# A change to a kernel

A Trainium2 kernel in Tile for eight cores. Each change is traced through the code before it is run; then its result is given, and at the end why.

## The reference

~~~python
import jax, jax.numpy as jnp
from jax import lax
import numpy as np
D_MODEL = 1024
BATCH = 1
SEQ = 1024
DEPTH = 1
CHUNK = 64
MIX_WIDTH = D_MODEL
CONV_WIDTH = MIX_WIDTH // 2
RET_WIDTH = MIX_WIDTH - CONV_WIDTH
RET_HEADS = 4
RET_HEAD_DIM = RET_WIDTH // RET_HEADS
CONV_KERNEL = 31
D_FF = 4 * D_MODEL
ROPE_BASE = 10000.0
EPS = 1e-6
IN_WIDTH = 2 * CONV_WIDTH + 4 * RET_WIDTH
kernel_name = "hybrid_conv_retention_encoder"
def rms_norm(x, g):
    xf = x.astype(jnp.float32)
    y = xf * lax.rsqrt(jnp.mean(xf * xf, axis=-1, keepdims=True) + EPS)
    return (y * g.astype(jnp.float32)).astype(x.dtype)
def layer_norm(x, g, b):
    xf = x.astype(jnp.float32)
    mu = jnp.mean(xf, axis=-1, keepdims=True)
    var = jnp.mean(jnp.square(xf - mu), axis=-1, keepdims=True)
    y = (xf - mu) * lax.rsqrt(var + EPS)
    return (y * g.astype(jnp.float32) + b.astype(jnp.float32)).astype(x.dtype)
def conv_group(u, w_dw, b_dw, ln_g, ln_b):
    a, gate = jnp.split(u, 2, axis=-1)
    h = a * jax.nn.sigmoid(gate)
    h = lax.conv_general_dilated(
        h, w_dw[:, None, :], window_strides=(1,),
        padding=[(CONV_KERNEL - 1, 0)],
        dimension_numbers=("NWC", "WIO", "NWC"),
        feature_group_count=CONV_WIDTH) + b_dw
    h = layer_norm(h, ln_g, ln_b)
    return jax.nn.silu(h)
def rotary(x, cos, sin):
    x1, x2 = jnp.split(x, 2, axis=-1)
    c = cos[None, :, None, :]
    s = sin[None, :, None, :]
    return jnp.concatenate([x1 * c - x2 * s, x1 * s + x2 * c], axis=-1)
def chunk_retention(q, k, v):
    b, s, h, d = q.shape
    n = s // CHUNK
    dt = q.dtype
    q = q.reshape(b, n, CHUNK, h, d)
    k = k.reshape(b, n, CHUNK, h, d)
    v = v.reshape(b, n, CHUNK, h, d)
    log_gamma = jnp.log(1.0 - jnp.exp2(-5.0 - jnp.arange(h, dtype=jnp.float32)))
    idx = jnp.arange(CHUNK, dtype=jnp.float32)
    dist = jnp.abs(idx[:, None] - idx[None, :])
    d_intra = jnp.exp(log_gamma[:, None, None] * dist[None]).astype(dt)
    w_key = jnp.exp(log_gamma[:, None] * (CHUNK - 1 - idx)[None]).astype(dt)
    w_qry = jnp.exp(log_gamma[:, None] * (idx + 1.0)[None]).astype(dt)
    g_chunk = jnp.exp(log_gamma * CHUNK).astype(dt)[None, :, None, None]
    scores = jnp.einsum("bnihd,bnjhd->bnhij", q, k) * d_intra
    o_intra = jnp.einsum("bnhij,bnjhe->bnihe", scores, v)
    kv = jnp.einsum("bnjhd,hj,bnjhe->nbhde", k, w_key, v)
    def step(state, kv_c):
        return state * g_chunk + kv_c, state
    _, s_prev = lax.scan(step, jnp.zeros((b, h, d, d), dt), kv)
    o_inter = jnp.einsum("bnihd,hi,nbhde->bnihe", q, w_qry, s_prev)
    return (o_intra + o_inter).reshape(b, s, h, d)
def retention_group(q, k, v, g, norm_g, cos, sin):
    b, s, _ = q.shape
    q = rotary(q.reshape(b, s, RET_HEADS, RET_HEAD_DIM), cos, sin)
    k = rotary(k.reshape(b, s, RET_HEADS, RET_HEAD_DIM), cos, sin) * (RET_HEAD_DIM ** -0.5)
    v = v.reshape(b, s, RET_HEADS, RET_HEAD_DIM)
    o = chunk_retention(q, k, v)
    o = rms_norm(o, norm_g.reshape(RET_HEADS, RET_HEAD_DIM))
    return o.reshape(b, s, RET_WIDTH) * jax.nn.silu(g)
def setup_float32(seed: int = 0) -> dict:
    key = jax.random.key(0)
    ks = jax.random.split(key, 16)
    f32 = jnp.float32
    nrm = lambda k, shape, scale: jax.random.normal(k, shape, f32) * scale
    return {
        "x": nrm(ks[0], (BATCH, SEQ, D_MODEL), 1.0),
        "norm1_g": 1.0 + nrm(ks[1], (DEPTH, D_MODEL), 0.02),
        "w_in": nrm(ks[2], (DEPTH, D_MODEL, IN_WIDTH), D_MODEL ** -0.5),
        "conv_w": nrm(ks[3], (DEPTH, CONV_KERNEL, CONV_WIDTH), CONV_KERNEL ** -0.5),
        "conv_b": nrm(ks[4], (DEPTH, CONV_WIDTH), 0.02),
        "conv_ln_g": 1.0 + nrm(ks[5], (DEPTH, CONV_WIDTH), 0.02),
        "conv_ln_b": nrm(ks[6], (DEPTH, CONV_WIDTH), 0.02),
        "ret_norm_g": 1.0 + nrm(ks[7], (DEPTH, RET_WIDTH), 0.02),
        "w_out": nrm(ks[8], (DEPTH, MIX_WIDTH, D_MODEL), MIX_WIDTH ** -0.5),
        "norm2_g": 1.0 + nrm(ks[9], (DEPTH, D_MODEL), 0.02),
        "w_ff1": nrm(ks[10], (DEPTH, D_MODEL, D_FF), D_MODEL ** -0.5),
        "w_ff2": nrm(ks[11], (DEPTH, D_FF, D_MODEL), D_FF ** -0.5),
        "final_g": 1.0 + nrm(ks[12], (D_MODEL,), 0.02),
    }
def reference_float32(x, norm1_g, w_in, conv_w, conv_b, conv_ln_g, conv_ln_b, ret_norm_g,
              w_out, norm2_g, w_ff1, w_ff2, final_g):
    s = x.shape[1]
    pos = jnp.arange(s, dtype=jnp.float32)
    inv_freq = ROPE_BASE ** (-jnp.arange(0, RET_HEAD_DIM, 2, dtype=jnp.float32) / RET_HEAD_DIM)
    ang = pos[:, None] * inv_freq[None, :]
    cos = jnp.cos(ang).astype(x.dtype)
    sin = jnp.sin(ang).astype(x.dtype)
    split_at = [2 * CONV_WIDTH + i * RET_WIDTH for i in range(4)]
    for l in range(DEPTH):
        h = rms_norm(x, norm1_g[l])
        u = h @ w_in[l]
        u_conv, q, k, v, g = jnp.split(u, split_at, axis=-1)
        a_out = conv_group(u_conv, conv_w[l], conv_b[l], conv_ln_g[l], conv_ln_b[l])
        b_out = retention_group(q, k, v, g, ret_norm_g[l], cos, sin)
        x = x + jnp.concatenate([a_out, b_out], axis=-1) @ w_out[l]
        h = rms_norm(x, norm2_g[l])
        x = x + jnp.square(jax.nn.relu(h @ w_ff1[l])) @ w_ff2[l]
    return rms_norm(x, final_g)
_first_inputs = setup_float32
def setup_float32(seed=0):
    import zlib
    import numpy as np
    out = dict(_first_inputs(seed))
    spreads = {}
    factors = {'norm1_g': 2.859,
     'conv_b': 15.958,
     'conv_ln_g': 46.488,
     'conv_ln_b': 52.475,
     'ret_norm_g': 20.415,
     'norm2_g': 10.484,
     'final_g': 8.263}
    for name, (base, spread) in spreads.items():
        noise = np.random.default_rng([zlib.crc32(name.encode()), seed]).standard_normal(out[name].shape)
        drawn = base * np.exp(spread * noise) if base else spread * noise
        out[name] = __import__('jax').numpy.asarray(drawn.astype(out[name].dtype))
    for name, factor in factors.items():
        out[name] = (out[name] * factor).astype(out[name].dtype)
    return out
_narrow_inputs = setup_float32
def setup_float32(seed=0):
    out = dict(_narrow_inputs(seed))
    wider = {'conv_ln_g': 4.18, 'conv_ln_b': 3.82, 'ret_norm_g': 3.73, 'final_g': 3.23}
    for name, times in wider.items():
        mean = out[name].mean()
        out[name] = (mean + times * (out[name] - mean)).astype(out[name].dtype)
    return out
_drawn_inputs = setup_float32
def setup_float32(seed=0):
    import zlib
    import numpy as np
    out = dict(_drawn_inputs(seed))
    spreads = {}
    factors = {}
    for name, (base, spread) in spreads.items():
        noise = np.random.default_rng([zlib.crc32(name.encode()), seed]).standard_normal(out[name].shape)
        drawn = base * np.exp(spread * noise) if base else spread * noise
        out[name] = __import__('jax').numpy.asarray(drawn.astype(out[name].dtype))
    for name, factor in factors.items():
        out[name] = (out[name] * factor).astype(out[name].dtype)
    return out
def setup_inputs():
    return {k: jnp.asarray(v).astype(jnp.bfloat16) for k, v in setup_float32(0).items()}
def reference(**inputs):
    out = reference_float32(**{k: v.astype(jnp.float32) for k, v in inputs.items()})
    return jax.tree.map(lambda v: v.astype(jnp.bfloat16), out)
~~~

## The kernel

This version passes the check below. Parts that the changes do not touch are left out, as marked.

~~~python
import numpy as np
import ml_dtypes
import concourse.bass as bass
from concourse import mybir
from concourse.libnrt import (
    get_dma_mask_from_physical,
    logical_to_physical_core_id,
    PhysicalAddress,
)
BF = mybir.dt.bfloat16
F32 = mybir.dt.float32
ALU = mybir.AluOpType
ACTF = mybir.ActivationFunctionType
ENG = mybir.EngineType
EPS = 1e-6
S, D, H, HD = 1024, 1024, 4, 128
NT = 31
P = 128
FF_LOC = 2048
# ... lines 20 to 26 left out
def _tables():
    pos = np.arange(S, dtype=np.float64)
    inv = 10000.0 ** (-np.arange(0, HD, 2, dtype=np.float64) / HD)
    ang = pos[:, None] * inv[None, :]
    lg = np.log(1.0 - np.exp2(-5.0 - np.arange(H, dtype=np.float64)))
    gq = np.exp(lg[None, :] * (pos[:, None] - 512.0))
    gk = np.exp(-lg[None, :] * (pos[:, None] - 512.0)) * HD ** -0.5
    j = np.arange(P)[:, None]
    i = np.arange(P)[None, :]
    ta = np.zeros((8, P, TA))
    tb = np.zeros((8, P, TB))
    for r in range(8):
        par = r % 2
        blocks = (r, r ^ 1)
        heads = (2 * par, 2 * par + 1)
        cs, sn = [], []
        for gt in (gk, gq):
            for b in blocks:
                rows = slice(b * P, (b + 1) * P)
                for h in heads:
                    cs.append(np.cos(ang[rows]) * gt[rows, h : h + 1])
                    sn.append(np.sin(ang[rows]) * gt[rows, h : h + 1])
        dm = []
        for h in heads:
            same = (j // 64) == (i // 64)
            dm.append(np.where(i >= j, 1.0, np.where(same, np.exp(2.0 * lg[h] * (j - i)), 0.0)))
        tb[r] = np.concatenate(cs + sn + dm, axis=1)
        mask = np.zeros((P, 16))
        for s in range(8):
            mask[:, s] = float(s % 2 == par and s // 2 < r // 2)
        mask[0:32, 8] = float(blocks[0] > 0)
        mask[32:64, 8] = float(blocks[1] > 0)
        mask[:, 9] = par
        mask[:, 10] = 1 - par
        own = [2 * par, 2 * par + 1, 2 - 2 * par, 3 - 2 * par]
        order = list(range(8)) + [8 + g * 4 + o for g in range(3) for o in own]
        perm = np.zeros((P, 24))
        for c, o in enumerate(order):
            perm[o, c] = 1.0
        sel = np.zeros((P, 62))
        for a in range(2):
            for t in range(NT):
                sel[t * 4 + 2 * par + a, a * NT + t] = 0.5
        ta[r] = np.concatenate([np.eye(P), np.tile(np.eye(64), (2, 1)), mask, perm, sel], axis=1)
    f = ml_dtypes.bfloat16
    return ta.reshape(8 * P, TA).astype(f), tb.reshape(8 * P, TB).astype(f)
def _peer(arm, rank):
    base = arm.logical - arm.logical % 8
    phys = logical_to_physical_core_id(base + rank, arm.node_id_4, trn_type="TRN2")
    pa = PhysicalAddress.from_phys(phys % 128, node_id=arm.node_id_4)
    mask = get_dma_mask_from_physical(arm.pa.phys, pa.phys)
    return pa, mask
def kernel(tc, ins, outs):
    nc = tc.nc
    out = outs[0]
    V, A, G, T = nc.vector, nc.scalar, nc.gpsimd, nc.tensor
    MUL, ADD, SUB = ALU.mult, ALU.add, ALU.subtract
    groups = [list(range(8))]
    ta_np, tb_np = _tables()
    taba = nc.inline_tensor(ta_np, name="taba")
    tabb = nc.inline_tensor(tb_np, name="tabb")
    pid = nc.partition_id()
    par = pid % 2
    npar = (pid + 1) % 2
    row0 = pid * P
    prow0 = (pid // 2) * 256 + npar * P
    halo0 = ((pid + 7) % 8) * P + 96
    phalo0 = (((pid // 2) * 2 + npar + 7) % 8) * P + 96
    x = ins["x"]
    w_in = ins["w_in"][0]
    def gate(ins_, *after):
        for a in after:
            tc.add_manual_dep(
                ins_.ins,
                a.ins.name,
                mybir.DependencyInfo(mybir.DependencyClass.Sync, mybir.DependencyReason.DATA),
                reason="load after",
            )
    from contextlib import ExitStack
    with ExitStack() as es:
        es.enter_context(nc.allow_low_precision("bf16 matmul operands"))
# ... lines 108 to 120 stand in the diff
        crecv = S_([P, 256], "crecv")
        rrecv = S_([P, 2, P], "rrecv")
        hpar = S_([P, 8, P], "hpar")
        fpar = S_([P, D], "fpar")
        gat = S_([P, 8, D], "gat")
        es.enter_context(
            tc.manual_schedule(engines={ENG.PE, ENG.Activation, ENG.DVE, ENG.SP, ENG.Pool})
        )
        ca = S_([P, TA], "ca")
        cb = S_([P, TB], "cb")
        xo = S_([P, 2, D], "xo")
        xh = S_([64, D], "xh")
        n1r = S_([8, P], "n1r")
        prow = S_([20, P], "prow")
        cbr = S_([1, 256], "cbr")
        cwr = S_([124, P], "cwr")
        wkv = wp.tile([P, 8, 2, 256], BF, name="wkv", tag="wkv")
        wq = wp.tile([P, 8, 256], BF, name="wq")
        wg = wp.tile([P, 8, 256], BF, name="wg")
        wag = wp.tile([P, 8, 2, 256], BF, name="wag", tag="wag")
        wo = wp.tile([P, 8, D], BF, name="wo")
        w1 = wp.tile([P, 8, FF_LOC], BF, name="w1")
        w2 = wp.tile([P, 16, D], BF, name="w2")
        ld = nc.sync.dma_start
        ld(out=xo[:, 0], in_=x[0, bass.ds(row0, P), :])
        nc.scalar.dma_start(out=ca[:], in_=taba[bass.ds(row0, P), :])
        nc.scalar.dma_start(out=n1r[:], in_=ins["norm1_g"].rearrange("o (a c) -> (o a) c", c=P))
        ld(out=xo[:, 1], in_=x[0, bass.ds(prow0, P), :])
        wkv_src = w_in[:, 1536:2560].rearrange("(k p) (t c) -> p k t c", p=P, c=512)
        def wkv_load(hf):
            for t in range(2):
                ld(out=wkv[:, 4 * hf : 4 * hf + 4, t], in_=wkv_src[:, 4 * hf : 4 * hf + 4, t, bass.ds(par * 256, 256)])
        wkv_load(0)
        ld(out=cwr[:], in_=ins["conv_w"].rearrange("o t (a c) -> (o t a) c", c=P))
        wkv_load(1)
        ld(out=xh[0:32], in_=x[0, bass.ds(halo0, 32), :])
        ld(out=xh[32:64], in_=x[0, bass.ds(phalo0, 32), :])
        ld(out=cb[:], in_=tabb[bass.ds(row0, P), :])
        ld(out=wq[:], in_=w_in[:, 1024:1536].rearrange("(k p) c -> p k c", p=P)[:, :, bass.ds(par * 256, 256)])
        wag_src = w_in[:, 0:1024].rearrange("(k p) (t c) -> p k t c", p=P, c=512)
        for t in (1, 0):
            ld(out=wag[:, :, t], in_=wag_src[:, :, t, bass.ds(par * 256, 256)])
        ld(out=wg[:], in_=w_in[:, 2560:3072].rearrange("(k p) c -> p k c", p=P)[:, :, bass.ds(par * 256, 256)])
        for k, (nm, n) in enumerate([("norm2_g", 8), ("conv_ln_g", 4), ("conv_ln_b", 4), ("ret_norm_g", 4)]):
            o = [0, 8, 12, 16][k]
            ld(out=prow[o : o + n, :], in_=ins[nm].rearrange("o (a c) -> (o a) c", c=P))
        ld(out=cbr[:], in_=ins["conv_b"][:, bass.ds(par * 256, 256)])
        cosT = cb[:, 0:512].rearrange("p (h c) -> p h c", c=64)
        sinT = cb[:, 512:1024].rearrange("p (h c) -> p h c", c=64)
        dm = cb[:, 1024:1280].rearrange("p (h c) -> p h c", c=P)
        ident = ca[:, 0:128]
        r64 = ca[:, 128:192]
        msk = ca[:, 192:208]
        perm = ca[0:20, 208:228]
        selw = ca[0:124, 232:294]
        warm = S_([P, 1], "warm", F32)
        V.memset(warm[:], 0.0)
        A.activation(warm[:], warm[:], ACTF.Silu)
        zer = S_([P, 512], "zer")
        V.memset(zer[:], 0.0)
        onesf = S_([P, P], "onesf", F32)
        V.memset(onesf[:], 1.0)
        ones1 = S_([1, P], "ones1")
        V.memset(ones1[:], 1.0)
        mh = S_([P, 4], "mh", F32)
        V.memset(mh[:], -0.5)
        V.memset(gat[:, 0:4], 0.0)
        G.memset(gat[:, 4:8], 0.0)
        def rsq(dst, src, n=1):
            G.tensor_scalar(dst, src, EPS, None, ADD)
            G.tensor_tensor(dst, dst, mh[0 : dst.shape[0], 0:n], ALU.pow)
        def sumsq(junk, src, scale, acc):
            V.scalar_tensor_tensor(junk, src, scale, src, MUL, MUL, accum_out=acc)
        with tc.collective(
            replica_groups=groups,
            shared_outs=[sall[:], crecv[:], rrecv[:], hpar[:], fpar[:], gat[:]],
            sems=7,
        ) as cc:
            s_state, s_c, s_r, s_h, s_f, s_g0, s_g1 = cc.sems
            def to_peer(dst, src, sem):
                for arm in tc.SwitchCoreId(engines=[ENG.Pool], n=128):
                    pa, mask = _peer(arm, (arm.logical % 8) ^ 1)
                    cc.remote_dma(dst, src, remote_sem=sem, pid=pa.pnc, routing_id=pa.rid, dma_engine_mask=mask)
                    cc.wait_inc(sem, mask.bit_count(), acquire=[dst])
            pwm = bank("pwm")
            for _ in range(7):
                T.matmul(pwm[:], zer[:, 0:P], zer[:], start=True, stop=True)
            xg = S_([P, 8, 320], "xg")
            xg4 = xg[:].rearrange("p k (b c) -> p k b c", b=2)
            ss1 = S_([P, 2], "ss1", F32)
            r1 = S_([P, 2], "r1", F32)
            junk = S_([P, D], "junk")
            g1 = S_([P, 8], "g1", F32)
            tp1 = bank("tp1")
            tx = [tbank("tx0"), tbank("tx1")]
            for b in range(2):
                for k in range(8):
                    T.transpose(tx[b][:, k, :], xo[:, b, k * P : (k + 1) * P], ident)
                if b == 0:
                    T.matmul(tp1[:, 0:8], n1r[:], ident[0:8, 0:8], start=True, stop=True)
                    V.tensor_copy(g1[:], tp1[:, 0:8])
                A.activation(junk[:], xo[:, b], ACTF.Square, scale=1.0 / 32, accum_out=ss1[:, b : b + 1])
                for q in range(2):
                    ks = slice(4 * q, 4 * q + 4)
                    if b and q:
                        for k in range(4, 8):
                            A.activation(xg4[:, k, b, 32:160], tx[b][:, k, :], ACTF.Copy, scale=g1[:, k : k + 1])
                    else:
                        V.tensor_tensor(
                            xg4[:, ks, b, 32:160], tx[b][:, ks, :], g1[:, ks].unsqueeze(2).to_broadcast([P, 4, P]), MUL
                        )
            rsq(r1[:], ss1[:], 2)
            mskf = S_([P, 16], "mskf", F32)
            V.tensor_copy(mskf[:], msk)
            T.matmul(tp1[:, 64:126], cwr[:], selw, start=True, stop=True)
            wT = S_([P, 2, NT], "wT")
            V.tensor_copy(wT[:].rearrange("p a t -> p (a t)"), tp1[:, 64:126])
            w64 = S_([P, 2, NT, 64], "w64")
            def w64_build(ct):
                G.tensor_tensor(
                    w64[:, ct],
                    r64.unsqueeze(1).to_broadcast([P, NT, 64]),
                    wT[:, ct].unsqueeze(2).to_broadcast([P, NT, 64]),
                    MUL,
                )
            w64_build(0)
            kq = S_([P, 8, P], "kq")
            rot = S_([P, 8, P], "rot")
            tA = S_([P, 8, P], "tA")
            tB = S_([P, 8, P], "tB")
            vb = S_([P, 4, P], "vb")
            def rotary(sl):
                q4 = kq[:, sl].rearrange("p h (t c) -> p h t c", t=2)
                a4 = tA[:, sl].rearrange("p h (t c) -> p h t c", t=2)
                b4 = tB[:, sl].rearrange("p h (t c) -> p h t c", t=2)
                o4 = rot[:, sl].rearrange("p h (t c) -> p h t c", t=2)
                c3, s3 = cosT[:, sl], sinT[:, sl]
                V.tensor_tensor(a4, q4, c3.unsqueeze(2).to_broadcast([P, 4, 2, 64]), MUL)
                V.tensor_tensor(b4[:, :, 0, :], q4[:, :, 1, :], s3, MUL)
                V.tensor_tensor(b4[:, :, 1, :], q4[:, :, 0, :], s3, MUL)
                V.tensor_tensor(o4[:, :, 0, :], a4[:, :, 0, :], b4[:, :, 0, :], SUB)
                V.tensor_tensor(o4[:, :, 1, :], a4[:, :, 1, :], b4[:, :, 1, :], ADD)
            def flat(ap):
                return ap.rearrange("p a c -> p (a c)")
            for b in range(2):
                pkv = bank("pkv")
                for k in range(8):
                    T.matmul(
                        pkv[:],
                        xg[:, k, b * 160 + 32 : b * 160 + 160],
                        wkv[:, k].rearrange("p t c -> p (t c)"),
                        start=k == 0,
                        stop=k == 7,
                    )
                A.activation(flat(kq[:, 2 * b : 2 * b + 2]), pkv[:, 0:256], ACTF.Copy, scale=r1[:, b : b + 1])
                V.tensor_scalar(flat(vb[:, 2 * b : 2 * b + 2]), pkv[:, 256:512], r1[:, b : b + 1], None, MUL)
            rotary(slice(0, 4))
            th = tbank("th")
            for k in range(8):
                T.transpose(th[:, k, 0:64], xh[:, k * P : (k + 1) * P], ident[0:64, 0:64])
            V.tensor_tensor(
                xg4[:, :, :, 0:32],
                th[:, :, 0:64].rearrange("p k (b c) -> p k b c", b=2),
                g1[:].unsqueeze(2).unsqueeze(3).to_broadcast([P, 8, 2, 32]),
                MUL,
            )
            ssh = S_([64, 1], "ssh", F32)
            A.activation(junk[0:64, :], xh[:], ACTF.Square, scale=1.0 / 32, accum_out=ssh[:])
            rh = S_([64, 1], "rh", F32)
            rsq(rh[:], ssh[:])
            G.tensor_tensor(rh[:], rh[:], mskf[0:64, 8:9], MUL)
            w64_build(1)
            dg = S_([P, 2, P], "dg", F32)
            dgh = S_([64, 64], "dgh", F32)
# ... lines 295 to 313 stand in the diff
                for b in range(2):
                    T.matmul(
                        pT[:, h * P : (h + 1) * P], rot[:, 2 * b + h, :], vb[:, 2 * b + h, :], start=b == 0, stop=b == 1
                    )
            for c in range(4):
                T.matmul(pS[:, c * P : (c + 1) * P], rot[:, c, :], vb[:, c, :], start=True, stop=True)
            st_mine = S_([P, 256], "st_mine")
            A.activation(st_mine[:], pT[:, 0:256], ACTF.Copy)
            inc_s = cc.remote_dma_broadcast_einops(
                sall[:], st_mine[:], remote_sem=s_state, repeat="R p f -> S p R f"
            )
            trig_s = cc.last_trigger
            cc.wait_inc(s_state, inc_s, acquire=[sall[:]])
            for a, base in ((2, 512), (3, 512), (0, 0), (1, 0)):
                off = (par if a % 2 == 0 else npar) * 256 + base
                d = ld(
                    out=wo[:, 2 * a : 2 * a + 2, :],
                    in_=ins["w_out"][0][bass.ds(off, 256), :].rearrange("(k p) c -> p k c", p=P),
                )
                gate(d, trig_s)
            w1s = ins["w_ff1"][0].rearrange("(k p) c -> p k c", p=P)
            w2s = ins["w_ff2"][0].rearrange("(k p) c -> p k c", p=P)
            for f in range(2):
                ld(out=w1[:, :, f * 512 : (f + 1) * 512], in_=w1s[:, :, f * 512 : (f + 1) * 512])
            mI = S_([P, 8, P], "mI")
            G.tensor_tensor(
                mI[:], ident.unsqueeze(1).to_broadcast([P, 8, P]), msk[:, 0:8].unsqueeze(2).to_broadcast([P, 8, P]), MUL
            )
            rotary(slice(4, 8))
# ... lines 343 to 360 stand in the diff
                    T.matmul(pr3[:, :, 32:160], onesf[:], dg[:], start=True, stop=True)
                    T.matmul(
# ... lines 363 to 382 stand in the diff
                psc[:].rearrange("p (b h c) -> p b (h c)", b=2, c=P),
# ... lines 384 to 540 stand in the diff
                gate(d, x2_i)
            ld(out=fg[:], in_=ins["final_g"][:].unsqueeze(0).to_broadcast([P, D]))
            ss2 = S_([P, 1], "ss2", F32)
            r2 = S_([P, 1], "r2", F32)
# ... lines 545 to 566 stand in the diff
            for b, q in ((1, 0), (1, 1), (0, 2), (1, 2), (0, 3), (1, 3)):
                ff1(b, q)
            fsend = S_([P, D], "fsend", tag="mI")
            for n in range(2):
                pp = bank("pp")
                for f in range(16):
                    T.matmul(pp[:], hid[:, 1, f, :], w2[:, f, n * 512 : (n + 1) * 512], start=f == 0, stop=f == 15)
                A.activation(fsend[:, n * 512 : (n + 1) * 512], pp[:], ACTF.Copy)
            to_peer(fpar[:], fsend[:], s_f)
            yp = wp.tile([P, 2, D], F32, name="yp", tag="wag")
            y, pre = yp[:, 0], yp[:, 1]
            ss3 = S_([P, 3], "ss3", F32)
            e3 = S_([P, 1], "e3", F32)
            V.scalar_tensor_tensor(pre, fpar[:], r2[:], x2[:], MUL, ADD)
            for c, (n0, nn) in enumerate(((0, 512), (512, 256), (768, 256))):
                ns = slice(n0, n0 + nn)
                pp = bank("pp")
                for f in range(16):
                    T.matmul(pp[:, 0:nn], hid[:, 0, f, :], w2[:, f, ns], start=f == 0, stop=f == 15)
                V.scalar_tensor_tensor(y[:, ns], pp[:, 0:nn], r2[:], pre[:, ns], MUL, ADD)
                A.activation(junk[:, ns], y[:, ns], ACTF.Square, scale=1.0 / 32, accum_out=ss3[:, c : c + 1])
                V.tensor_tensor(y[:, ns], y[:, ns], fg[:, ns], MUL)
                if c == 1:
                    V.scalar_tensor_tensor(e3[:], ss3[:, 0:1], EPS, ss3[:, 1:2], ADD, ADD)
            r3 = S_([P, 1], "r3", F32)
            G.tensor_tensor(r3[:], ss3[:, 2:3], e3[:], ADD)
            G.tensor_tensor(r3[:], r3[:], mh[:, 0:1], ALU.pow)
            fin = [S_([P, 512], f"fin{n}", tag=("zer", "sm")[n]) for n in range(2)]
            V.tensor_scalar(fin[0][:], y[:, 0:512], r3[:], None, MUL)
            A.activation(fin[1][:], y[:, 512:1024], ACTF.Copy, scale=r3[:])
            for arm in tc.SwitchCoreId(engines=[ENG.Pool], n=128):
                r = arm.logical % 8
                pa, mask = _peer(arm, 0)
                tot = 0
                if r == 0:
                    base = arm.logical - arm.logical % 8
                    for o in range(8):
                        srcp = logical_to_physical_core_id(base + o, arm.node_id_4, trn_type="TRN2")
                        tot += get_dma_mask_from_physical(srcp % 128, arm.pa.phys).bit_count()
                for n in range(2):
                    cc.remote_dma(
                        gat[:, r, n * 512 : (n + 1) * 512],
                        fin[n][:],
                        remote_sem=(s_g0, s_g1)[n],
                        pid=pa.pnc,
                        routing_id=pa.rid,
                        dma_engine_mask=mask,
                    )
                if r == 0:
                    for n in range(2):
                        cc.wait_inc((s_g0, s_g1)[n], tot, acquire=[gat[:, :, n * 512 : (n + 1) * 512]])
            for n in range(2):
                ld(
                    out=out[0].rearrange("(r p) c -> p r c", p=P)[:, :, n * 512 : (n + 1) * 512],
                    in_=gat[:, :, n * 512 : (n + 1) * 512],
                )
~~~

## The check

Each version is built for the chip and then run in the instruction-level simulator with its race detector on. The run must end, and the outputs must be finite and agree with the reference within bounds. A version can fail by a data race, a semaphore race, a deadlock, NaN or inf, wrong values, a read of memory that it has not written, or a refusal by the build. The simulator fills memory that was never written with NaN and refuses most reads of bytes that still belong to an earlier tile. Tile gives a tile its slot at its first write; tiles of one tag take their slots in the order in which the code first writes them, while other ready work may be reordered; a deadlock over slots is found when the kernel is built. The race detector takes semaphore waits and drains, with what follows from them, as order. Queue order serves between TensorE's matmuls and transposes, except in the row-tile case below; on another engine it does not order a compute instruction's write after an earlier compute instruction's read, whatever the distance. It also counts as data races, when nothing orders them, two engines on one PSUM bank and 32-partition quadrant, reads included; two matmuls from different row tiles of one tiling mode into one bank and quadrant; and two Pool instructions in which different Q7 cores both read or both write the same 16 partitions, the cores being counted from each operand's start partition. A wait on an engine's compute instruction covers its earlier compute instructions. Most reads of SBUF or PSUM bytes last written under another tensor's name are refused, padding included.

## Change 1, to the kernel above

~~~diff
--- before.py
+++ after.py
@@ -108,13 +108,11 @@
         wp = es.enter_context(tc.tile_pool(name="wp", bufs=1))
         sp = es.enter_context(tc.tile_pool(name="sp", bufs=1))
         rp = es.enter_context(tc.tile_pool(name="rp", bufs=2))
-        pm = es.enter_context(tc.tile_pool(name="pm", bufs=4, space=bass.MemoryType.PSUM))
-        pt = es.enter_context(tc.tile_pool(name="pt", bufs=2, space=bass.MemoryType.PSUM))
-        pc = es.enter_context(tc.tile_pool(name="pc", bufs=1, space=bass.MemoryType.PSUM))
+        pm = es.enter_context(tc.tile_pool(name="pm", bufs=8, space=bass.MemoryType.PSUM))
         def bank(name):
             return pm.tile([P, 512], F32, name=name, tag="mm")
         def tbank(name):
-            return pt.tile([P, 8, P], BF, name=name, tag="tp")
+            return pm.tile([P, 8, P], BF, name=name, tag="mm")
         def S_(shape, name, dt=BF, tag=None):
             return sp.tile(shape, dt, name=name, tag=tag or name)
         sall = S_([P, 8, 256], "sall")
@@ -295,19 +293,13 @@
             for b in range(2):
                 V.tensor_scalar(dg[:, b], ident, r1[:, b : b + 1], None, MUL)
             V.tensor_scalar(dgh[:], ident[0:64, 0:64], rh[:], None, MUL)
-            pq = bank("pq")
+            pq = [bank("pq0"), bank("pq1")]
             for b in range(2):
                 for k in range(8):
                     T.matmul(
-                        pq[:, b * 256 : b * 256 + 256],
-                        xg[:, k, b * 160 + 32 : b * 160 + 160],
-                        wq[:, k, :],
-                        start=k == 0,
-                        stop=k == 7,
-                    )
-                A.activation(
-                    flat(kq[:, 4 + 2 * b : 6 + 2 * b]), pq[:, b * 256 : b * 256 + 256], ACTF.Copy, scale=r1[:, b : b + 1]
-                )
+                        pq[b][:, 0:256], xg[:, k, b * 160 + 32 : b * 160 + 160], wq[:, k, :], start=k == 0, stop=k == 7
+                    )
+                A.activation(flat(kq[:, 4 + 2 * b : 6 + 2 * b]), pq[b][:, 0:256], ACTF.Copy, scale=r1[:, b : b + 1])
             pS = bank("pS")
             pT = bank("pT")
             for h in range(2):
@@ -343,18 +335,17 @@
             sS = S_([P, 512], "sS")
             A.activation(sS[:], pS[:], ACTF.Copy)
             hT = S_([P, 2, 320], "hT")
-            pcv = [pc.tile([P, 2, 256], F32, name=f"pcv{i}") for i in range(2)]
-            tqk = tbank("tqk")
-            qkT = S_([P, 8, P], "qkT")
             rbc = S_([P, 320], "rbc", F32)
-            def inproj(ps, ct, half):
+            def inproj(ct, half):
+                ps = bank("pag")
                 for k in range(8):
                     T.matmul(
                         ps[:, 0:320], wag[:, k, half, ct * P : (ct + 1) * P], xg[:, k, :], start=k == 0, stop=k == 7
                     )
+                return ps
+            qkT = S_([P, 8, P], "qkT")
             for ct in range(2):
-                pag = [bank("pga"), bank("pgb")]
-                inproj(pag[1], ct, 1)
+                pgt = inproj(ct, 1)
                 if ct == 0:
                     pr = bank("pr")
                     pr3 = pr[:, 0:320].rearrange("p (b c) -> p b c", b=2)
@@ -363,20 +354,28 @@
                         pr3[:, :, 0:32], onesf[0:64, :], dgh[:].rearrange("p (b c) -> p b c", b=2), start=True, stop=True
                     )
                     A.activation(rbc[:], pr[:, 0:320], ACTF.Copy)
-                inproj(pag[0], ct, 0)
+                    tqk = tbank("tqk")
+                    for h in range(8):
+                        T.transpose(tqk[:, h, :], rot[:, h, :], ident)
+                pa_ = inproj(ct, 0)
                 gg = rp.tile([P, 320], BF, name="gg")
                 aa = rp.tile([P, 320], BF, name="aa")
                 tg = rp.tile([P, 320], BF, name="tg")
-                V.tensor_tensor(gg[:], pag[1][:, 0:320], rbc[:], MUL)
+                V.tensor_tensor(gg[:], pgt[:, 0:320], rbc[:], MUL)
                 A.activation(tg[:], gg[:], ACTF.Tanh, scale=0.5)
-                V.tensor_tensor(aa[:], pag[0][:, 0:320], rbc[:], MUL)
+                V.tensor_tensor(aa[:], pa_[:, 0:320], rbc[:], MUL)
                 V.scalar_tensor_tensor(hT[:, ct, :], tg[:], 1.0, aa[:], ADD, MUL)
-            for h in range(8):
-                T.transpose(tqk[:, h, :], rot[:, h, :], ident)
-            A.activation(flat(qkT[:]), flat(tqk[:]), ACTF.Copy)
+                if ct == 0:
+                    A.activation(flat(qkT[:]), flat(tqk[:]), ACTF.Copy)
+            pst0 = bank("pst0")
+            for r in range(8):
+                T.matmul(pst0[:, 0:256], mI[:, r, :], sall[:, r, :], start=r == 0, stop=r == 7)
             psc = bank("psc")
             for c in range(4):
                 T.matmul(psc[:, c * P : (c + 1) * P], qkT[:, c, :], qkT[:, 4 + c, :], start=True, stop=True)
+            tpar = bank("tpar")
+            T.matmul(tpar[:, 0:20], prow[:], perm, start=True, stop=True)
+            st0 = S_([P, 2, 256], "st0")
             sm = S_([P, 4, P], "sm")
             V.tensor_tensor(
                 sm[:].rearrange("p (b h) c -> p b (h c)", b=2),
@@ -384,157 +383,171 @@
                 flat(dm).unsqueeze(1).to_broadcast([P, 2, 256]),
                 MUL,
             )
-            tpar = bank("tpar")
-            T.matmul(tpar[:, 0:20], prow[:], perm, start=True, stop=True)
+            for b in range(2):
+                V.scalar_tensor_tensor(
+                    st0[:, b], sS[:, 256 - b * 256 : 512 - b * 256], mskf[:, 9 + b : 10 + b], pst0[:, 0:256], MUL, ADD
+                )
             parc = S_([P, 20], "parc", F32)
             V.tensor_copy(parc[:], tpar[:, 0:20])
             g2, lng, lnb, rg = (parc[:, a:b] for a, b in ((0, 8), (8, 12), (12, 16), (16, 20)))
+            cpar = S_([P, 2, 2, 256], "cpar")
+            csend = S_([P, 256], "csend")
+            bst = S_([P, 3, 6], "bst", F32)
+            mv = S_([P, 2], "mv", F32)
             def taps(ct):
+                pcv = [bank("pcv"), bank("pcv")]
                 h3 = hT[:, ct].rearrange("p (b c) -> p b c", b=2)
                 for t in range(NT):
                     for i in range(2):
                         jj = t % 2
-                        last = T.matmul(
-                            pcv[i][64 * jj : 64 * jj + 64, ct, :],
+                        T.matmul(
+                            pcv[i][64 * jj : 64 * jj + 64, 0:256],
                             w64[64 * i : 64 * i + 64, ct, t, :],
                             h3[64 * i : 64 * i + 64, :, 2 + t : 2 + t + P],
                             start=t < 2,
                             stop=t >= NT - 2,
                             skip_group_check=True,
                         )
-                return last
-            pg = bank("pg")
-            gs = S_([P, 4, P], "gs")
-            for b in range(2):
-                for k in range(8):
-                    T.matmul(
-                        pg[:, b * 256 : b * 256 + 256],
-                        xg[:, k, b * 160 + 32 : b * 160 + 160],
-                        wg[:, k, :],
-                        start=k == 0,
-                        stop=k == 7,
-                    )
-                A.activation(
-                    flat(gs[:, 2 * b : 2 * b + 2]), pg[:, b * 256 : b * 256 + 256], ACTF.Silu, scale=r1[:, b : b + 1]
-                )
-            pst0 = bank("pst0")
-            for r in range(8):
-                T.matmul(pst0[:, 0:256], mI[:, r, :], sall[:, r, :], start=r == 0, stop=r == 7)
-            st0 = S_([P, 2, 256], "st0")
-            for b in range(2):
-                V.scalar_tensor_tensor(
-                    st0[:, b], sS[:, 256 - b * 256 : 512 - b * 256], mskf[:, 9 + b : 10 + b], pst0[:, 0:256], MUL, ADD
-                )
+                A.activation(cpar[:, ct, 0], pcv[0][:, 0:256], ACTF.Copy)
+                V.tensor_copy(cpar[:, ct, 1], pcv[1][:, 0:256])
+            def conv_rows(ct):
+                pcs = bank("pcs")
+                T.matmul(
+                    pcs[:, 0:256].rearrange("p (b c) -> p b c", b=2),
+                    ones1[:],
+                    cbr[:, ct * P : (ct + 1) * P].unsqueeze(1).to_broadcast([1, 2, P]),
+                    start=True,
+                    stop=False,
+                    skip_group_check=True,
+                )
+                for b in (1, 0):
+                    for i in range(2):
+                        o = b * P + i * 64
+                        T.matmul(
+                            pcs[:, o : o + 64],
+                            cpar[:, ct, i, b * P : b * P + P],
+                            r64,
+                            start=False,
+                            stop=True,
+                            skip_group_check=True,
+                        )
+                c_i = A.activation(csend[:, ct * P : (ct + 1) * P], pcs[:, P : 2 * P], ACTF.Copy)
+                V.bn_stats(bst[:, ct], pcs[:, 0:P])
+                return pcs, c_i
+            taps(0)
             po = bank("po")
             for c in (2, 3, 0, 1):
-                hs = slice(c * P, (c + 1) * P)
-                T.matmul(po[:, hs], sm[:, c, :], vb[:, c, :], start=True, stop=False)
-                T.matmul(po[:, hs], qkT[:, 4 + c, :], st0[:, c // 2, (c % 2) * P : (c % 2 + 1) * P], start=False, stop=True)
+                T.matmul(po[:, c * P : (c + 1) * P], sm[:, c, :], vb[:, c, :], start=True, stop=False)
+                T.matmul(
+                    po[:, c * P : (c + 1) * P],
+                    qkT[:, 4 + c, :],
+                    st0[:, c // 2, (c % 2) * P : (c % 2 + 1) * P],
+                    start=False,
+                    stop=True,
+                )
             sso = S_([P, 4], "sso", F32)
             for c in range(4):
                 pc_ = po[:, c * P : (c + 1) * P]
                 A.activation(junk[:, 0:P], pc_, ACTF.Square, scale=HD ** -0.5, accum_out=sso[:, c : c + 1])
             ro = S_([P, 4], "ro", F32)
             rsq(ro[:], sso[:], 4)
-            taps(0)
+            pcs0, _ = conv_rows(0)
             taps(1)
+            gs = S_([P, 4, P], "gs")
             yr = S_([P, 4, P], "yr")
-            for c in (2, 3, 0, 1):
-                V.scalar_tensor_tensor(yr[:, c, :], po[:, c * P : (c + 1) * P], ro[:, c : c + 1], gs[:, c, :], MUL, MUL)
-            ty = tbank("ty")
-            for c in (2, 3, 0, 1):
-                T.transpose(ty[:, c, :], yr[:, c, :], ident)
+            ty = [tbank("ty0"), tbank("ty1")]
             rsend = S_([P, 2, P], "rsend")
             rown = S_([P, 2, P], "rown")
-            V.tensor_tensor(rsend[:], ty[:, 2:4, :], rg[:, 0:2].unsqueeze(2).to_broadcast([P, 2, P]), MUL)
+            def grows(b):
+                pg = bank("pg")
+                for k in range(8):
+                    T.matmul(
+                        pg[:, 0:256], xg[:, k, b * 160 + 32 : b * 160 + 160], wg[:, k, :], start=k == 0, stop=k == 7
+                    )
+                return pg
+            def gated(b, pg):
+                A.activation(flat(gs[:, 2 * b : 2 * b + 2]), pg[:, 0:256], ACTF.Silu, scale=r1[:, b : b + 1])
+                for c in (2 * b, 2 * b + 1):
+                    V.scalar_tensor_tensor(
+                        yr[:, c, :], po[:, c * P : (c + 1) * P], ro[:, c : c + 1], gs[:, c, :], MUL, MUL
+                    )
+            def ret_cols(b, dst):
+                for h in range(2):
+                    T.transpose(ty[b][:, h, :], yr[:, 2 * b + h, :], ident)
+                V.tensor_tensor(dst[:], ty[b][:, 0:2, :], rg[:, 0:2].unsqueeze(2).to_broadcast([P, 2, P]), MUL)
+            pg1 = grows(1)
+            pcs1, cs_i = conv_rows(1)
+            to_peer(crecv[:], csend[:], s_c)
+            gated(1, pg1)
+            pg0 = grows(0)
+            ret_cols(1, rsend)
             to_peer(rrecv[:], rsend[:], s_r)
-            V.tensor_tensor(rown[:], ty[:, 0:2, :], rg[:, 0:2].unsqueeze(2).to_broadcast([P, 2, P]), MUL)
-            pcs = bank("pcs")
-            T.matmul(
-                pcs[:].rearrange("p (b c) -> p b c", b=2),
-                ones1[:],
-                cbr[:].unsqueeze(1).to_broadcast([1, 2, 256]),
-                start=True,
-                stop=False,
-                skip_group_check=True,
-            )
-            cpar = S_([P, 2, 512], "cpar")
-            A.activation(cpar[:, 0, :], pcv[0][:].rearrange("p a c -> p (a c)"), ACTF.Copy)
-            V.tensor_copy(cpar[:, 1, :], pcv[1][:].rearrange("p a c -> p (a c)"))
-            for b in (1, 0):
-                for ct in range(2):
-                    for i in range(2):
-                        o = b * 256 + ct * P + i * 64
-                        T.matmul(
-                            pcs[:, o : o + 64],
-                            cpar[:, i, ct * 256 + b * P : ct * 256 + b * P + P],
-                            r64,
-                            start=False,
-                            stop=True,
-                            skip_group_check=True,
-                        )
-            csend = S_([P, 256], "csend")
-            cs_i = A.activation(csend[:], pcs[:, 256:512], ACTF.Copy)
-            to_peer(crecv[:], csend[:], s_c)
             for f in range(2, 4):
                 d = ld(out=w1[:, :, f * 512 : (f + 1) * 512], in_=w1s[:, :, f * 512 : (f + 1) * 512])
                 gate(d, cs_i)
-            bst = S_([P, 2, 6], "bst", F32)
-            mv = S_([P, 2], "mv", F32)
-            V.bn_stats(bst[:, 0], pcs[:, 0:256])
             pw = [bank("pw0"), bank("pw1")]
-            def wout(src, kk, start, stop):
-                for n in range(2):
+            def wout(n, src, kk, stop=False):
+                for c in range(4):
                     for a in range(len(kk)):
                         T.matmul(
-                            pw[n][:],
+                            pw[n][:, c * P : (c + 1) * P],
+                            wo[:, kk[a], (4 * n + c) * P : (4 * n + c + 1) * P],
                             src[:, a, :],
-                            wo[:, kk[a], n * 512 : (n + 1) * 512],
-                            start=start and a == 0,
+                            start=False,
                             stop=stop and a == len(kk) - 1,
+                            skip_group_check=True,
                         )
-            wout(rown, (4, 5), True, False)
-            wout(rrecv, (6, 7), False, False)
-            V.bn_stats(bst[:, 1], crecv[:])
+            for n in range(2):
+                for c in range(4):
+                    T.matmul(
+                        pw[n][:, c * P : (c + 1) * P],
+                        xo[:, 0, (4 * n + c) * P : (4 * n + c + 1) * P],
+                        ident,
+                        start=True,
+                        stop=False,
+                        skip_group_check=True,
+                    )
+            V.bn_stats(bst[:, 2], crecv[:])
             V.bn_aggr(mv[:], bst[:].rearrange("p a c -> p (a c)"))
             lrs = S_([P, 1], "lrs", F32)
             rsq(lrs[:], mv[:, 1:2])
+            gated(0, pg0)
+            ret_cols(0, rown)
+            for n in range(2):
+                wout(n, rown, (4, 5))
             zc = S_([P, 4, P], "zc")
-            V.tensor_scalar(flat(zc[:, 0:2]), pcs[:, 0:256], mv[:, 0:1], lrs[:], SUB, MUL)
+            V.tensor_scalar(zc[:, 0, :], pcs0[:, 0:P], mv[:, 0:1], lrs[:], SUB, MUL)
+            V.tensor_scalar(zc[:, 1, :], pcs1[:, 0:P], mv[:, 0:1], lrs[:], SUB, MUL)
             V.tensor_scalar(flat(zc[:, 2:4]), crecv[:], mv[:, 0:1], lrs[:], SUB, MUL)
-            tz = tbank("tz")
+            tz = [tbank("tz0"), tbank("tz1")]
             yTc = S_([P, 4, P], "yTc")
+            wout(0, rrecv, (6, 7))
             for ct in range(4):
-                T.transpose(tz[:, ct, :], zc[:, ct, :], ident)
-            for ct in range(4):
+                T.transpose(tz[ct // 2][:, ct % 2, :], zc[:, ct, :], ident)
                 A.activation(
-                    yTc[:, ct, :], tz[:, ct, :], ACTF.Silu, scale=lng[:, ct : ct + 1], bias=lnb[:, ct : ct + 1]
-                )
-            wout(yTc, (0, 1), False, False)
-            wout(yTc[:, 2:4], (2, 3), False, True)
-            x2b = S_([P, D], "x2b", tag="tA")
-            x2 = S_([P, D], "x2", F32)
-            th2 = tbank("th2")
+                    yTc[:, ct, :], tz[ct // 2][:, ct % 2, :], ACTF.Silu, scale=lng[:, ct : ct + 1], bias=lnb[:, ct : ct + 1]
+                )
+            wout(1, rrecv, (6, 7))
+            wout(0, yTc, (0, 1))
+            wout(0, yTc[:, 2:4], (2, 3), True)
+            wout(1, yTc, (0, 1, 2, 3), True)
             hT2 = S_([P, 8, P], "hT2")
-            for n in range(2):
-                ns = slice(n * 512, (n + 1) * 512)
-                V.tensor_tensor(x2b[:, ns], pw[n][:], xo[:, 0, ns], ADD)
-                for k in range(4 * n, 4 * n + 4):
-                    T.transpose(th2[:, k, :], x2b[:, k * P : (k + 1) * P], ident)
-            for n in range(2):
-                nv = 4 if n == 0 else 2
+            x2T = S_([P, 8, P], "x2T", tag="tA")
+            x2 = S_([P, D], "x2")
+            def gain2(n, c0, c1):
                 V.tensor_tensor(
-                    hT2[:, 4 * n : 4 * n + nv, :],
-                    th2[:, 4 * n : 4 * n + nv, :],
-                    g2[:, 4 * n : 4 * n + nv].unsqueeze(2).to_broadcast([P, nv, P]),
+                    hT2[:, 4 * n + c0 : 4 * n + c1, :],
+                    pw[n][:, c0 * P : c1 * P].rearrange("p (c r) -> p c r", r=P),
+                    g2[:, 4 * n + c0 : 4 * n + c1].unsqueeze(2).to_broadcast([P, c1 - c0, P]),
                     MUL,
                 )
-            for k in (6, 7):
-                A.activation(hT2[:, k, :], th2[:, k, :], ACTF.Copy, scale=g2[:, k : k + 1])
+            gain2(0, 0, 4)
+            gain2(1, 0, 2)
+            for c in (2, 3):
+                A.activation(hT2[:, 4 + c, :], pw[1][:, c * P : (c + 1) * P], ACTF.Copy, scale=g2[:, 4 + c : 5 + c])
             to_peer(hpar[:], hT2[:], s_h)
-            for n in range(2):
-                ns = slice(n * 512, (n + 1) * 512)
-                x2_i = V.tensor_tensor(x2[:, ns], pw[n][:], xo[:, 0, ns], ADD)
+            A.activation(flat(x2T[:, 0:4]), pw[0][:], ACTF.Copy)
+            x2_i = V.tensor_copy(flat(x2T[:, 4:8]), pw[1][:])
             fg = S_([P, D], "fg")
             for f in range(4):
                 d = ld(out=w2[:, 4 * f : 4 * f + 4], in_=w2s[:, 4 * f : 4 * f + 4])
@@ -545,22 +558,29 @@
             hid = wp.tile([P, 2, 16, P], BF, name="hid", tag="wkv")
             hidv = hid[:].rearrange("p b f c -> p f b c")
             src = (hT2, hpar)
-            def ff1(b, q):
+            def ff1(b, q, parts=1):
                 pf = bank("pf")
-                for f in range(4 * q, 4 * q + 4):
-                    for k in range(8):
-                        T.matmul(
-                            pf[:, (f % 4) * P : (f % 4 + 1) * P],
-                            w1[:, k, f * P : (f + 1) * P],
-                            src[b][:, k, :],
-                            start=k == 0,
-                            stop=k == 7,
-                        )
+                n = 8 // parts
+                for k0 in range(0, 8, n):
+                    for f in range(4 * q, 4 * q + 4):
+                        for k in range(k0, k0 + n):
+                            T.matmul(
+                                pf[:, (f % 4) * P : (f % 4 + 1) * P],
+                                w1[:, k, f * P : (f + 1) * P],
+                                src[b][:, k, :],
+                                start=k == 0,
+                                stop=k == 7,
+                                skip_group_check=parts > 1,
+                            )
                 rl = rp.tile([P, 512], BF, name="rl")
                 A.activation(rl[:], pf[:], ACTF.Relu)
                 V.tensor_tensor(hid[:, b, 4 * q : 4 * q + 4, :].rearrange("p f c -> p (f c)"), rl[:], rl[:], MUL)
-            ff1(0, 0)
+            ff1(0, 0, 2)
             ff1(0, 1)
+            tx2 = tbank("tx2")
+            for k in range(8):
+                T.transpose(tx2[:, k, :], x2T[:, k, :], ident)
+            V.tensor_copy(x2[:], flat(tx2[:]))
             A.activation(junk[:], x2[:], ACTF.Square, scale=1.0 / 32, accum_out=ss2[:])
             V.tensor_scalar(r2[:], ss2[:], EPS, None, ADD)
             V.reciprocal(r2[:], r2[:])
~~~

### Trace

1. Diff in order.
 - Pools: three PSUM pools become one, `pm`, bufs=8, tag "mm"; `tbank` uses it too.
 - `pq` becomes two banks.
 - `inproj` takes its own bank; `tqk` transposes and the `qkT` copy move into ct 0.
 - `pst0`, `psc`, `tpar` and `st0` move up.
 - `taps` takes two fresh `pcv` banks per ct and copies to `cpar` [P,2,2,256]. `conv_rows(ct)` makes `pcs0`/`pcs1`, fills `csend` halves and `bst` [P,3,6].
 - `grows`, `gated`, `ret_cols` replace the `pg`/`yr`/`ty` block; `s_c` is sent before `s_r`.
 - `wout` now makes transposed output in `pw`, with the residual put in by an identity matmul.
 - `hT2` reads `pw`; `x2T` (tag "tA") feeds `tx2`, then bf16 `x2`.
 - `ff1` gains `parts`; `ff1(0, 0, 2)`.

2. Space and slots. A bank is 512 × 4 = 2048 bytes, a `tbank` 8 × 128 × 2 = 2048 bytes, and 8 slots fill the 16 KiB. Does any first write need a ninth slot whose release lies later on TensorE? In first-write order the start is pwm, tx0, tp1, tx1, pkv, pkv, th, pq0. `pwm` has no reader, the tx readers need only g1, and `tp1` ends at the `wT` copy, so pq1, pT and pS find room. The ct loop opens pgt, pr, tqk, pa_, then two more; `A.activation(flat(qkT[:]), ...)` ends `tqk` and needs nothing later.

3. Tight stretch after `taps(1)`: `po`, `pcs0`, two `pcv`, `pg1`, `pcs1` make 6. The `pcv` pair ends at `cpar` before `pcs1` is written. At `pw1` the holders are po, pcs0, pcs1, pg0, ty1, pw0, pw1: 7. `ty0` makes at most 8, and `gated(0, pg0)` frees po and pg0 first. `tz0` and `tz1` then stand with pw0 and pw1: 4. No cycle shows.

4. `taps`: t=0 and t=1 have `start`, on partitions 0:64 and 64:128, so on different quadrants, and i=0 and i=1 use different banks. Each start clears only its own quadrants. Row tiles i=0 and i=1 never share a bank. T=15 and t=30 accumulate. This is sound.

5. `conv_rows`: one start matmul covers columns 0:256, setting their bits, and the four r64 matmuls with start=False add to them, columns o = 128, 192, 0, 64. All are set. `cpar[:, ct, i, b*P : b*P + P]` is written by both engines before. ScalarE and VectorE both read `pcs`, in one bank; Tile serialises a same-bank pair of two engines within a tensor. `bst` slots 0 and 1 come from 128 columns each and slot 2 from 256; the Trainium skill does not say how the aggregate weighs counts, so this point is left aside.

6. Peer traffic: on Pool, c send and wait, r send and wait, then `rsq(lrs)`. The c send needs only `csend`; the r send needs `rsend`, which comes from `gated(1)` and `ret_cols(1)` with no need of a remote value. Both cores of a pair do likewise, so no cycle appears; `crecv` and `rrecv` are taken through `acquire`. Before `wout(0, rrecv, ...)` TensorE has already issued everything `rsend` needs.

7. `po` groups: for each c, a start matmul followed at once by its partner, so each slice is complete before the next start clears bits. `pq`, `pg`, `pst0` have one group per bank. `pr3` has two starts, neither followed by an accumulation. These are closed by their own loops.

8. Residual in `pw`. For each n, c runs 0 to 3: matmul into `pw[n][:, c * P : (c + 1) * P]` with `start=True, stop=False`. All four slices are in one 2 KiB bank, M = 128, so all quadrants. Are the four first products still marked as written when `wout` arrives with `start=False`? The Trainium skill's page on PSUM says a start matmul clears the bits of the whole bank on the quadrants written, whatever columns it writes, and that a matmul without it overwrites where the bit is clear. By hand: c=0 sets columns 0:128; c=1 clears the bank and sets 128:256; c=2 clears and sets 256:384; c=3 clears and sets 384:512. Only the last slice stays marked.

9. Then `wout(n, rown, (4, 5))`, c=0, a=0, k=4: bits clear, so it overwrites the residual x in columns 0:128; a=1 adds. c=1 and c=2 go the same way; c=3 adds onto the residual. So 6 of the 8 model chunks lose x. Nothing re-adds it: `x2T` and `hT2` read `pw` directly. `skip_group_check=True` stands on these matmuls, so a check on groups is not expected to speak.
 How large? x has scale 1, while the mix is perhaps some tens because of conv_ln_g and ret_norm_g, so this loss alone is a few percent of x2.

10. `ff1(0, 0, 2)`: n = 4, k0 in (0, 4), f 0 to 3 inside. First half: f=0 k=0 starts, k=1..3 add; f=1 k=0 `start` clears the whole bank's bits, f=0's columns included; f=2 and f=3 likewise. After k0=0 only columns 384:512 are marked. Second half: f=0 k=4 has start=False on clear bits and overwrites; k=5..7 add to that. So f=0, 1, 2 contain only k=4..7, half of the contraction; f=3 is complete. `A.activation(rl[:], pf[:], ACTF.Relu)` then reads finite but wrong sums, and the square follows.
 With `parts=1` each f finishes k=0..7 before the next start, so the other calls stand.

11. Weight of step 10: 3 of 16 local hidden chunks of the core's own rows are wrong, with error of the order of the value itself. norm2_g has scale about 10, so relu squared gives large values, and the FF term carries much of the output. The error is then far beyond rounding, perhaps a quarter of the FF term.

12. Remaining operands: `x2T` takes tA's slot, whose last read was `rotary(slice(4, 8))`; both 2048 bytes. `tx2` transposes are 128 by 128 bf16 into a bf16 tile. VectorE takes one PSUM input in `gated` (`po`) with `ro` and `gs` in SBUF. `x2` is written before the Square and before `pre`. The final norm lines that were left out do not bear on this.

13. Weighing. No slot cycle, unordered access or unwritten read was found. Two faults are certain on every schedule: the residual lost in 6 chunks (met first) and half sums in `ff1(0, 0, 2)`, the larger. The data stay finite, since overwritten sums are ordinary numbers. The run is expected to end with outputs that disagree with the reference.

Verdict before the run: it gives wrong values (chance of passing: 4 in 100).

### Result

The version gave wrong values.

~~~text
AssertionError: relative error 2.255005e-01 > 2e-2
assert 0.22550047057550524 < 0.02
~~~

## Trying a fix

Steps 8 to 10 already found this fault. The relative error 2.255005e-01 against 2e-2 has two sources: `start=True` on every slice `c` of `pw[n]`, losing the residual in 6 of 8 chunks, and `start=k == 0` in `ff1(0, 0, 2)`, halving three hidden chunks' sums.

~~~diff
--- before.py
+++ after.py
@@ -504,5 +504,5 @@
                         xo[:, 0, (4 * n + c) * P : (4 * n + c + 1) * P],
                         ident,
-                        start=True,
+                        start=c == 0,
                         stop=False,
                         skip_group_check=True,
@@ -569,5 +569,5 @@
                                 w1[:, k, f * P : (f + 1) * P],
                                 src[b][:, k, :],
-                                start=k == 0,
+                                start=k == 0 and (parts == 1 or f == 4 * q),
                                 stop=k == 7,
                                 skip_group_check=parts > 1,
~~~

Each bank with interleaved slices now gets one clearing start, at its first matmul. The first products of the other slices find clear bits and overwrite, and every later product adds. Calls with `parts=1` keep their flags. Slots and order do not change. What remains open is precision with `x2` in bf16, and `V.bn_aggr` over groups of 128, 128 and 256 values, which is right only if it weighs the counts. Both are likely harmless. Chance of passing: 88 in 100.

The patched version passed the check.

The run confirms that the two start flags together bring the outputs within bounds; the patched version was not run on a chip. Neither flag was tested alone, so each one's share of the error stays unmeasured. The patch cures the fault, adds no order and gives up no part of the change. The two points that the forecast left open, the bf16 `x2` and the unequal groups in `V.bn_aggr`, passed within bounds. The printed code shows no other place to mend.

## Why change 1 failed

The rule is from the Trainium skill's PSUM page: a start clears the written-bits of the whole 2 KiB bank on the quadrants it writes, and a matmul without it overwrites where a bit is clear. The same page says that a chip gives wrong numbers here and no error. Before the change `ff1` had the same flag, but finished all eight k of a slice before the next start; the residual was added by VectorE, outside the accumulation.

The trace in hindsight. Steps 8 to 10 decided it, with the true rule and correct counts. Step 12's "final norm lines that were left out" is false: those lines are printed, and only lines 20 to 26 are left out.

Step 1 is false in that `psc` moves up: it keeps its place after the ct loop, and `pst0` now comes before it. Step 3 is false in "The `pcv` pair ends at `cpar` before `pcs1` is written": the first write of `pcs1` is the matmul of `ones1` and `cbr`, which does not need `cpar`. Its count of 6 already holds both `pcv` banks, and its list of 7 at `pw1` is right. Step 6 is false in placing waits on Pool: `cc.wait_inc` in `to_peer` only declares that the count will come and holds no engine; later uses of `crecv` and `rrecv` wait for it. Step 6 is also false in "with no need of a remote value": `rsend` comes from `po`, which reads `st0`, and `st0` comes through `pst0` from `sall`, which the other cores fill by broadcast. There is still no cycle, because each core's broadcast sends `st_mine`, which needs no remote value. None of these touches the verdict.

The sizes in steps 9 and 11, "a few percent" and "a quarter of the FF term", were guesses, not separated by the runs. Step 5 left the `bn_aggr` weighting open; the patched version keeps those lines and passes, which settles it for this check.

To carry over. When accumulation in one PSUM bank is reordered so that several column slices stay open together, run the start flags by hand: a start is safe only while no other slice in that bank and quadrant holds a partial sum that a later product must join. With all slices open together, that leaves only the first matmul there.
